# A change to a kernel

A Trainium2 kernel in raw Bass. Each change is traced through the code before it is run; then its result is given, and at the end why.

## The inputs

From the reference program:

~~~python
D_MODEL = 1024
BATCH = 1
SEQ = 256
DEPTH = 2
CHUNK = 64
N_MIXERS = 2
N_HEADS = 16
HEAD_DIM = D_MODEL // N_HEADS
IDX_HEADS = 8
IDX_DIM = 64
TOPK_MAX = 256
Q_BLOCK = 128
ATTN_SPLITS = (D_MODEL, 2 * D_MODEL, 3 * D_MODEL,
               3 * D_MODEL + IDX_HEADS * IDX_DIM,
               3 * D_MODEL + IDX_HEADS * IDX_DIM + IDX_DIM)
ATTN_PROJ = 3 * D_MODEL + IDX_HEADS * IDX_DIM + IDX_DIM + IDX_HEADS
SSM_WIDTH = D_MODEL
SSM_GROUP = 16
SSM_GROUPS = SSM_WIDTH // SSM_GROUP
SSM_STATE = 64
SSM_GROUP_BLOCK = 16
D_FF = 2816
CONV_WIDTH = 3
EPS = 1e-6
kernel_name = 'hybrid_dsa_s5_convffn_adaln'
_drawn_inputs = setup_inputs
def setup_inputs(seed: int = 0) -> dict:
    key = jax.random.key(seed)
    ks = jax.random.split(key, 24)
    f32 = jnp.float32
    n_attn = (DEPTH + 1) // 2
    n_ssm = DEPTH // 2
    G, P, GS = SSM_GROUPS, SSM_STATE, SSM_GROUP
    def nrm(k, shape, std):
        return std * jax.random.normal(k, shape, f32)
    lam_im_base = math.pi * jnp.arange(P, dtype=f32)
    return {
        'x': nrm(ks[0], (BATCH, SEQ, D_MODEL), 1.0),
        'c': nrm(ks[1], (BATCH, D_MODEL), 1.0),
        'mod_w': nrm(ks[2], (DEPTH, D_MODEL, 6 * D_MODEL), 0.5 * D_MODEL ** -0.5),
        'mod_b': nrm(ks[3], (DEPTH, 6 * D_MODEL), 0.02),
        'norm_mix_g': 1.0 + nrm(ks[4], (DEPTH, D_MODEL), 0.02),
        'norm_ffn_g': 1.0 + nrm(ks[5], (DEPTH, D_MODEL), 0.02),
        'attn_w_in': nrm(ks[6], (n_attn, D_MODEL, ATTN_PROJ), D_MODEL ** -0.5),
        'attn_w_out': nrm(ks[7], (n_attn, D_MODEL, D_MODEL), D_MODEL ** -0.5),
        'ssm_w_in': nrm(ks[8], (n_ssm, D_MODEL, SSM_WIDTH), D_MODEL ** -0.5),
        'ssm_lam_re': -0.5 + nrm(ks[9], (n_ssm, G, P), 0.01),
        'ssm_lam_im': lam_im_base + nrm(ks[10], (n_ssm, G, P), 0.01),
        'ssm_log_dt': jax.random.uniform(ks[11], (n_ssm, G), f32,
                                         minval=math.log(1e-3), maxval=math.log(1e-1)),
        'ssm_b_re': nrm(ks[12], (n_ssm, G, P, GS), (2.0 * GS) ** -0.5),
        'ssm_b_im': nrm(ks[13], (n_ssm, G, P, GS), (2.0 * GS) ** -0.5),
        'ssm_c_re': nrm(ks[14], (n_ssm, G, GS, P), 0.5),
        'ssm_c_im': nrm(ks[15], (n_ssm, G, GS, P), 0.5),
        'ssm_d': nrm(ks[16], (n_ssm, G, GS), 1.0),
        'ssm_w_glu': nrm(ks[17], (n_ssm, SSM_WIDTH, 2 * D_MODEL), SSM_WIDTH ** -0.5),
        'ffn_w_up': nrm(ks[18], (DEPTH, D_MODEL, 2 * D_FF), D_MODEL ** -0.5),
        'ffn_conv_w': nrm(ks[19], (DEPTH, CONV_WIDTH, 2 * D_FF), CONV_WIDTH ** -0.5),
        'ffn_conv_b': nrm(ks[20], (DEPTH, 2 * D_FF), 0.02),
        'ffn_w_down': nrm(ks[21], (DEPTH, D_FF, D_MODEL), D_FF ** -0.5),
        'final_g': 1.0 + nrm(ks[22], (D_MODEL,), 0.02),
    }
def setup_inputs(seed=0):
    import zlib
    import numpy as np
    out = dict(_drawn_inputs(seed))
    spreads = {}
    factors = {'norm_mix_g': 2.717,
     'norm_ffn_g': 6.643,
     'ssm_lam_re': 200.0,
     'ffn_conv_b': 7.192,
     'final_g': 24.568,
     'ssm_lam_im': 64.0,
     'ssm_log_dt': 64.0,
     'ssm_b_re': 64.0,
     'ssm_b_im': 64.0,
     'ssm_c_re': 64.0,
     'ssm_c_im': 64.0}
    for name, (base, spread) in spreads.items():
        noise = np.random.default_rng([zlib.crc32(name.encode()), seed]).standard_normal(out[name].shape)
        drawn = base * np.exp(spread * noise) if base else spread * noise
        out[name] = __import__('jax').numpy.asarray(drawn.astype(out[name].dtype))
    for name, factor in factors.items():
        out[name] = (out[name] * factor).astype(out[name].dtype)
    return out
~~~

## The kernel

This version passes the check below. Parts that the changes do not touch are left out, as marked.

~~~python
from contextlib import ExitStack
import numpy as np
import concourse.bass as bass
from concourse import mybir
from concourse.bass import ds
F32 = mybir.dt.float32
F32R = mybir.dt.float32r
ALU = mybir.AluOpType
ACT = mybir.ActivationFunctionType
AX = mybir.AxisListType
P = 128
D = 1024
KT = D // P
T = 256
# ... lines 15 to 19 left out
FT = FF // P
EPS = 1e-6
RAW, SPL = 6, 3
N_IN = 30
# ... lines 24 to 28 left out
W_OUT = W_IN + N_IN
# ... lines 30 to 34 left out
S_KI, S_WI, S_QI, S_Q, S_K, S_V = 0, 1, 2, 6, 14, 22
CH = 6 * D // 512
MS = 4
C_PROJ, C_ATT, C_FFN = 4, 6, 14
# ... lines 39 to 46 left out
TAKEN = -3.3e38
# ... lines 48 to 51 left out
def build(nc, t):
    with ExitStack() as ctx:
        def sb(name, shape, dt=F32):
            return ctx.enter_context(nc.sbuf_tensor(name, shape, dt))
        def sem(name):
            return ctx.enter_context(nc.semaphore(name))
# ... lines 58 to 61 left out
        whi = sb("whi", [P, SPL, 1024], F32R)
        wlo = sb("wlo", [P, SPL, 1024], F32R)
# ... lines 64 to 69 left out
        arena = sb("arena", [P, 22528])
        ident = sb("ident", [P, P])
        ones = sb("ones", [P, P])
        craw = sb("craw", [P, KT])
        cond = sb("cond", [P, KT, 3])
        picks = sb("picks", [P, 2])
# ... lines 76 to 78 left out
        modb = sb("modb", [P, 2 * 48])
        gains = sb("gains", [P, 5, KT])
# ... lines 81 to 86 left out
        epsc = sb("epsc", [P, 1])
# ... lines 88 to 95 left out
        qkv = carve(cur, N_IN * T).rearrange("p (n t) -> p n t", n=N_IN)
        stage = carve(cur, 2 * 3 * T).rearrange("p (a n t) -> p a n t", a=2, n=3)
        rbuf = carve(cur, 8 * T).rearrange("p (b h t) -> p b h t", b=4, h=2)
        scr = carve(cur, 384)
# ... lines 100 to 104 left out
        max8 = carve(cur, 16).rearrange("p (q n) -> p q n", q=2)
# ... lines 106 to 139 left out
        qkv_f = arena[:, 0:N_IN * T]
# ... lines 141 to 148 left out
        up = ctx.enter_context(nc.psum_tensor("up", [P, 2, 512], F32))
        gv = ctx.enter_context(nc.psum_tensor("gv", [P, 512], F32))
        misc = ctx.enter_context(nc.psum_tensor("misc", [P, 512], F32))
# ... lines 152 to 155 left out
        early_in = sem("early_in")
# ... lines 157 to 163 left out
        hi_ready, lo_ready, slot_used = sem("hi_ready"), sem("lo_ready"), sem("slot_used")
        first_hi, first_lo, first_used = sem("first_hi"), sem("first_lo"), sem("first_used")
        ones_in = sem("ones_in")
# ... lines 167 to 170 left out
        mod_col = sem("mod_col")
        amul_ready = sem("amul_ready")
# ... lines 173 to 179 left out
        qkv_ready = sem("qkv_ready")
        idx_done, idx_relu, idx_acc = sem("idx_done"), sem("idx_relu"), sem("idx_acc")
        wit_ready = sem("wit_ready")
        sel = sem("sel")
# ... lines 184 to 204 left out
        idx_bank = [acc[:, 0, 0:T], acc[:, 1, 0:T], acc[:, 2, 0:T], acc[:, 3, 0:T], up[:, 0, 0:T], up[:, 1, 0:T]]
        block = ctx.enter_context(nc.Block())
        @block.sync
        def _(sp_):
            def load_w(n, i=0, free=True):
                if free:
                    sp_.wait_ge(lo_ready, n + RAW * i - RAW + 1)
                sp_.dma_start(raw[:, n % RAW, :], t["w"][n + RAW * i, :, :]).then_inc(w_loaded[n % RAW], 16)
            def load_m(c, i=0):
                for s in range(MS):
                    if not (isinstance(c, int) and isinstance(i, int) and c + i == 0):
                        sp_.wait_ge(mod_used, (c + i - 1) * MS + s + 1)
                    sp_.dma_start(mraw[:, s, :], t["mw"][(c + i) * MS + s, :, :]).then_inc(m_loaded[s], 16)
            def load_half(n, h):
                sp_.dma_start(raw_half[:, n, h, :], t["w"][n, :, 512 * h:512 * h + 512]).then_inc(
                    (w_first, w_loaded)[h][n], 16)
            def load_early(c):
                for s in range((c - 1) * MS, c * MS):
# ... lines 223 to 233 stand in the diff
            load_early(2)
            load_early(3)
            for n in range(RAW):
                load_half(n, 1)
            for dst, name in ((conv[:], "conv"), (dcol[:], "dcol"), (slope[:], "slope"), (ndist, "ndist")):
                sp_.dma_start(dst, t[name]).then_inc(small_in, 16)
            load_m(4)
            with sp_.Fori(0, 4) as i:
                for n in range(RAW, 2 * RAW):
# ... lines 243 to 245 left out
            def load_att(c, i=0):
                for s in range(MS):
                    sp_.wait_ge(mod_used, (c - 2 + 2 * i) * MS + s + 1)
                    sp_.dma_start(mslot[c % 2][s], t["mw"][(c + 2 * i) * MS + s, :, :]).then_inc((m_loaded, m_odd)[c % 2][s], 16)
            with sp_.Fori(0, 3) as i:
# ... lines 251 to 255 left out
            with sp_.Fori(0, 9) as i:
                for n in range(W_FFN0 + RAW, W_FFN0 + 2 * RAW):
                    load_w(n, i)
                load_m(C_FFN + 1, i)
# ... lines 260 to 265 left out
            with sp_.Fori(0, loops) as i:
# ... lines 267 to 270 left out
            for m in range(KT):
                sp_.wait_ge(fin_ready, m + 1)
                sp_.dma_start(t["out"][:, m, :], tmp[:, m, :]).then_inc(out_done, 16)
            sp_.wait_ge(out_done, 16 * KT)
        @block.tensor
        def _(pe):
            def three(out, n, cols, xh, xl, first, last, skip=False):
                w_h, w_l = whi[:, n % SPL, cols:cols + P], wlo[:, n % SPL, cols:cols + P]
# ... lines 279 to 281 left out
            def project(out, n, i=0, phase=None):
                pe.wait_ge(lo_ready, n + RAW * i + 1)
                for k in range(KT):
                    if phase is not None:
                        pe.wait_ge(act_lo, KT * phase + k + 1)
                    mm = three(out, n, k * P, hh[:, k, :], hl[:, k, :], k == 0, k == KT - 1)
                mm.then_inc(slot_used, 1)
            def gemv(c, i=0, slots=range(MS)):
                odd = c % 2
                if c >= 2 and not odd and slots[0] == 0:
                    pe.wait_ge(gm_ready, c // 2 + i)
                for s in slots:
                    src = mraw[:, s, :]
                    if c >= C_FFN:
                        pe.wait_ge(m_loaded[s], 16 * (c - C_FFN // 2 + 2 * i))
                    elif c == 0:
                        pe.wait_ge(m_loaded[s], 16)
                    elif c < 4:
                        src = early[:, (c - 1) * MS + s, :]
                        pe.wait_ge(m_early[(c - 1) * MS + s], 16)
                    elif not odd:
                        pe.wait_ge(m_loaded[s], 16 * (c // 2 + i))
                    else:
                        src = mslot[1][s]
                        pe.wait_ge(m_odd[s], 16 * ((c - 3) // 2 + i))
                    for kk in range(2):
                        k = 2 * s + kk
                        j = k % 4
                        mm = pe.matmul(gv[32 * j:32 * j + 2, :], cond[:, k, 1 - odd:3 - odd],
                                       src[:, kk * 512:kk * 512 + 512], start=(k < 4 and not odd),
                                       stop=(k >= 4 and odd == 1), skip_group_check=True)
                    mm.then_inc(mod_used, 1)
            def columns(pair, i=0):
                pe.wait_ge(gm_ready, pair + i + 1)
                if pair:
                    pe.wait_ge(mod_col, pair + i)
                for q in range(4):
                    mm = pe.matmul(misc[:, 2 * q:2 * q + 2], gm[:, q * P:(q + 1) * P], picks[:], start=True, stop=True)
# ... lines 320 to 322 left out
            def part(out, n, tiles, phase):
                pe.wait_ge(lo_ready, n + 1)
                for k in tiles:
                    pe.wait_ge(act_lo, KT * phase + k + 1)
                    mm = three(out, n, k * P, hh[:, k, :], hl[:, k, :], k == 0, k == KT - 1, skip=True)
                    if k == KT - 1:
                        mm.then_inc(slot_used, 1)
            def project_two(outs, n, phase, opened=False, tiles=range(KT)):
                pe.wait_ge(lo_ready, n + 2)
                for k in tiles:
                    pe.wait_ge(act_lo, KT * phase + k + 1)
                    for j in range(2):
                        mm = three(outs[j], n + j, k * P, hh[:, k, :], hl[:, k, :], k == 0 and not opened,
                                   k == KT - 1, skip=True)
                        if k == KT - 1:
                            mm.then_inc(slot_used, 1)
            def norm(n, pairs, spread, meanwhile=None):
                if pairs:
                    pe.wait_ge(gm_ready, pairs)
                for k in range(KT):
                    pe.wait_ge(sq_ready, KT * n + k + 1)
                    mm = pe.matmul(gv[32 * (k % 4):32 * (k % 4) + 1, 0:T], ones[:, 0:1], tmp[:, k, :],
# ... lines 345 to 347 left out
                if pairs:
                    pe.wait_ge(mod_col, pairs)
                for h in range(2):
                    mm = pe.matmul(misc[:, 8 + h:9 + h], gm[:, h * P:(h + 1) * P], picks[:, 0:1], start=True, stop=True)
# ... lines 352 to 356 left out
            def spread_root(n, spread):
                for h in range(2):
                    pe.wait_ge(diag_ready, 2 * n + h + 1)
                    mm = pe.matmul(spread[:, h * P:(h + 1) * P], ones[:], diag[:, h, :], start=True, stop=True)
                mm.then_inc(rstd_ready, 1)
            def half(n, h):
                pe.wait_ge((first_lo, lo_ready)[h], n + 1)
                for kk in range(4):
                    k = 4 * h + kk
                    pe.wait_ge(act_lo, k + 1)
                    w_h, w_l = whi_half[:, n, kk * P:(kk + 1) * P], wlo_half[:, n, kk * P:(kk + 1) * P]
                    pe.matmul(idx_bank[n], w_h, hh[:, k, :], start=(k == 0), stop=False, skip_group_check=True)
                    pe.matmul(idx_bank[n], w_h, hl[:, k, :], start=False, stop=False, skip_group_check=True)
                    mm = pe.matmul(idx_bank[n], w_l, hh[:, k, :], start=False, stop=(k == KT - 1), skip_group_check=True)
                mm.then_inc((first_used, slot_used)[h], 1)
            pe.wait_ge(set_up, 4)
            pe.wait_ge(ones_in, 16 * N_ONES)
            norm(0, 0, None)
            pe.wait_ge(cond_ready, 1)
            gemv(0)
# ... lines 377 to 414 stand in the diff
                pe.wait_ge(stage_ready, 6 if isinstance(p, int) and p < 2 else 3 * (p + 1))
                if not (isinstance(p, int) and p < 2):
                    pe.wait_ge(v_ready, p - 1)
                for e in range(2):
                    r = HD * e
                    pe.matmul(acc[:, 2 * a + e, 0:T], stage[r:r + HD, a, 0, P:T], stage[r:r + HD, a, 1, :],
                              start=True, stop=True)
                    pe.matmul(acc[:, 2 * a + e, T:T + P], stage[r:r + HD, a, 0, 0:P], stage[r:r + HD, a, 1, 0:P],
                              start=True, stop=True)
                for kt in range(2):
                    mm = pe.transpose(acc[:, 2 * a + kt, 384:512], stage[:, a, 2, kt * P:(kt + 1) * P], ident[:])
                mm.then_inc(s_done, 1)
            def turn(p, a):
                pe.wait_ge(p_ready, 4 * (p + 1))
                pe.wait_ge(act_lo, KT + p)
                for e in range(2):
                    for b, src in ((0, T), (1, 0), (2, P)):
                        mm = pe.transpose(up[:, e, b * P:(b + 1) * P], sp[:, a, e, src:src + P], ident[:])
                mm.then_inc(tr_done, 1)
            def values(p, a):
                pe.wait_ge(tr_out, p + 1)
                pe.wait_ge(v_ready, p + 1)
                for e in range(2):
                    rows = slice(HD * e, HD * e + HD)
                    v0, v1 = vsb[:, a, 0, rows], vsb[:, a, 1, rows]
                    pe.matmul(up[rows, 0, 384:512], v0, pt[:, a, e, 0:P], start=True, stop=True)
                    pe.matmul(up[rows, 1, 384:512], v0, pt[:, a, e, P:2 * P], start=True, stop=False)
                    mm = pe.matmul(up[rows, 1, 384:512], v1, pt[:, a, e, 2 * P:3 * P], start=False, stop=True)
# ... lines 443 to 445 left out
            gemv(C_ATT)
            gemv(C_ATT + 1)
# ... lines 448 to 451 left out
            gemv(C_ATT + 2)
            with pe.Fori(0, 2) as i:
                for h in range(2):
                    scores(2 * i + 3 + h, (1 + h) % 2)
                    turn(2 * i + 1 + h, (1 + h) % 2)
                    if h == 0:
                        gemv(C_ATT + 3, i, range(2))
# ... lines 459 to 461 left out
                    if h == 0:
                        gemv(C_ATT + 3, i, range(2, MS))
                    else:
                        gemv(C_ATT + 4, i)
            for p in range(5, PAIRS):
# ... lines 467 to 477 left out
                if p + 2 < PAIRS:
                    gemv(C_ATT + p + 2)
            part(acc[:, 1, 0:T], W_OUT + 1, range(4, 6), 1)
            project_two((acc[:, 0, 0:T], acc[:, 1, 0:T]), W_OUT, 1, tiles=range(6, KT))
            for m in range(2, KT):
                if m >= 4:
                    pe.wait_ge(x_upd, m - 3)
                project(acc[:, m % 4, 0:T], W_OUT + m)
            norm(1, C_FFN // 2, misc[:, T:2 * T])
            def ffn_phase(layer, base, phase):
                def up_step(par, n_v, i=0):
                    project(up[:, par, 0:T], n_v, i)
                    project(up[:, par, T:2 * T], n_v + 1, i)
                def down_step(par, n, i, s, last=False):
# ... lines 492 to 498 left out
                    mm.then_inc(slot_used, 1)
                for bank in (acc[:, 0, :], acc[:, 1, :], acc[:, 2, :], acc[:, 3, :], up[:, 0, :]):
                    open_bank(bank)
                project_two((up[:, 0, 0:T], up[:, 0, T:2 * T]), base, phase, opened=True)
# ... lines 503 to 511 left out
                if layer == 0:
                    with pe.Fori(0, 5) as i:
                        gemv(C_FFN, i)
                        two_steps(2 * i)
                        gemv(C_FFN + 1, i)
                        two_steps(2 * i + 1, i)
                else:
                    with pe.Fori(0, 10) as i:
# ... lines 520 to 523 left out
            def lag_kernels(mts):
                for mt in mts:
                    for q in range(4):
                        pair = mt * 4 + q
                        for r in range(2):
                            mm = pe.matmul(up[32 * q:32 * q + 32, mt // 4, (mt % 4) * P:(mt % 4 + 1) * P],
# ... lines 530 to 534 left out
            norm(2, CH, misc[:, T:2 * T], lambda: lag_kernels(range(5, KT - 1)))
            lag_kernels(range(KT - 1, KT)).then_inc(k_done, 1)
            def transpose_b(mt):
# ... lines 538 to 540 left out
                for r, bank in ((0, gv), (1, misc)):
                    for q in range(4):
                        mm = pe.transpose(bank[:, q * P:(q + 1) * P], bpow_r[:, r, (4 * mt + q) * P:(4 * mt + q + 1) * P],
                                          ident[:])
                mm.then_inc(bt_done, 1)
            def stack_u(mt):
                pe.wait_ge(u_ready, mt + 1)
                for q in range(4):
                    for l in range(LCH):
                        mm = pe.matmul(acc[32 * l:32 * l + 32, mt % 2, T + q * NJ:T + (q + 1) * NJ],
                                       ident[:, 32 * q:32 * q + 32], u[:, mt, :, l], start=True, stop=True)
# ... lines 552 to 564 left out
            def lags(mt):
# ... lines 566 to 569 left out
                y = up[:, mt % 2, 0:T].rearrange("p (j l) -> p j l", l=LCH)
# ... lines 571 to 573 left out
            def emit(mt):
# ... lines 575 to 577 left out
                y = up[:, mt % 2, 0:T].rearrange("p (j l) -> p j l", l=LCH)
# ... lines 579 to 586 left out
            for m in range(KT + 2):
                if m < KT:
# ... lines 589 to 592 left out
                    elif m > 1:
                        project(acc[:, m % 2, 0:T], W_SIN + m)
# ... lines 595 to 607 left out
            for m in range(KT):
                for g in range(2):
# ... lines 610 to 616 left out
                    elif m > 0:
                        project(acc[:, 2 * (m % 2) + g, 0:T], W_GLU + 2 * m + g)
            pe.wait_ge(set_up, 5)
            norm(3, CH, misc[:, T:2 * T])
            ffn_phase(1, W_FFN1, 5)
            norm(4, CH, misc[:, T:2 * T])
        @block.scalar
        def _(act):
            def split_hi(n, i=0, ring=True):
                act.wait_ge(w_loaded[n % RAW], 16 * (n // RAW + 1 + i))
                if ring:
                    act.wait_ge(slot_used, n + RAW * i - SPL + 1)
                act.activation(whi[:, n % SPL, :], raw[:, n % RAW, :], ACT.Copy).then_inc(hi_ready, 1)
            def row_out(pair, i=0):
                act.wait_ge(mod_used, 2 * MS * (pair + i + 1))
                if pair:
                    act.wait_ge(cols_done, pair + i)
                act.activation(gm[:], gv[:], ACT.Copy).then_inc(gm_ready, 1)
            def load_m(c, i=0):
                for s in range(MS):
                    act.dma_start(mslot[c % 2][s], t["mw"][(c + i) * MS + s, :, :]).then_inc((m_loaded, m_odd)[c % 2][s], 16)
# ... lines 638 to 644 left out
            def root(norm):
# ... lines 646 to 648 left out
                act.activation(gm[:, 0:T], gv[:, 0:T], ACT.Copy).then_inc(sum_row, 1)
                act.wait_ge(csum, norm + 1)
                act.activation(rt[:], misc[:, 8:10], ACT.Sqrt, scale=1.0 / D, bias=epsc[:, 0:1]).then_inc(rt_ready, 1)
            def fetch_root():
                act.activation(idle[:], epsc[:], ACT.Sqrt)
# ... lines 654 to 658 left out
            for dst, name in ((prm[:, 0:PRM_IN, :], "prm"), (jrow[:], "jrow")):
                act.dma_start(dst, t[name]).then_inc(prm_in, 16)
# ... lines 661 to 668 left out
            act.wait_ge(ones_in, 16 * N_ONES)
# ... lines 670 to 673 left out
            def first_half(n, h):
                act.wait_ge((w_first, w_loaded)[h][n], 16)
                if h:
                    act.wait_ge(first_used, n + 1)
                act.activation(whi_half[:, n, :], raw_half[:, n, h, :], ACT.Copy).then_inc((first_hi, hi_ready)[h], 1)
# ... lines 679 to 683 left out
            row_out(0)
            first_half(0, 0)
            first_half(1, 0)
            act.wait_ge(mod_col, 1)
            for k in range(4):
                first_in(k)
            for n in range(2, RAW):
                first_half(n, 0)
            row_out(1)
            first_half(0, 1)
            first_half(1, 1)
            act.wait_ge(mod_col, 2)
            for k in range(4, KT):
                first_in(k)
            for n in range(2, RAW):
                first_half(n, 1)
            for n in range(RAW):
                act.wait_ge(slot_used, n + 1)
                act.activation(qkv[:, n, :], idx_bank[n], ACT.Copy).then_inc(qkv_ready, 1)
                if n % 2:
                    act.wait_ge(w_loaded[n // 2], 16 * 2)
                    act.activation(whi[:, n // 2, :], raw[:, n // 2, :], ACT.Copy).then_inc(hi_ready, 1)
                if n == 3:
                    act.wait_ge(act_lo, KT)
# ... lines 708 to 728 stand in the diff
                    act.activation(sp[:, a, e, 0:T], sp[:, a, e, 0:T], ACT.Exp, bias=nmx[:, a, e:e + 1],
                                   accum_out=rs[:, a, e:e + 1]).then_inc(exp_done, 1)
                    act.activation(sp[:, a, e, T:T + P], sp[:, a, e, T:T + P], ACT.Exp,
                                   bias=nmx[:, a, 2 + e:3 + e], accum_out=rs[:, a, 2 + e:3 + e]).then_inc(exp_done, 1)
            def turned_out(p, a):
                act.wait_ge(tr_done, p + 1)
                act.activation(pt[:, a, :, :], up[:, :, 0:384], ACT.Copy).then_inc(tr_out, 1)
                act.wait_ge(pv_done, p + 1)
                act.activation(hh_f[:, ds(p * T, T)].rearrange("p (b t) -> p b t", b=2), up[:, :, 384:512],
                               ACT.Copy).then_inc(act_hi, 1)
            act.activation(idle[:], epsc[:], ACT.Exp)
            exps(0, 0)
            exps(1, 1)
            row_out(C_ATT // 2)
            turned_out(0, 0)
            with act.Fori(0, 2) as i:
                for h in range(2):
                    exps(2 * i + 2 + h, h % 2)
                    if h:
                        row_out(C_ATT // 2 + 1, i)
                    turned_out(2 * i + 1 + h, (1 + h) % 2)
            for p in range(5, PAIRS):
                if p + 1 < PAIRS:
                    exps(p + 1, (p + 1) % 2)
                if p == 6:
                    row_out((C_ATT + p) // 2)
                turned_out(p, p % 2)
            fetch_root()
            for m in range(KT):
                if m < KT - 1:
                    split_hi(W_OUT + m + SPL)
                square(1, m)
            root(1)
            split_hi(W_FFN0 + 2)
            norm_hi(1, 2, 24)
            def ffn_phase(layer, base):
                def chain_a(par, s, need):
                    act.wait_ge(slot_used, need)
                    for e in range(2):
                        act.activation(cb[:, par, e, :], up[:, par, e * T:(e + 1) * T], ACT.Identity,
                                       scale=conv[:, layer, 2, ds(s + e * FT, 1)],
                                       bias=conv[:, layer, 3, ds(s + e * FT, 1)]).then_inc(tap, 1)
                def chain_b(par, s, cnt, down_used=None):
# ... lines 772 to 774 left out
                    if down_used is not None:
                        act.wait_ge(slot_used, down_used)
                    act.activation(ah[:, par, :], ab[:, par, :], ACT.Copy).then_inc(a_hi, 1)
                off = FT * layer
                def step(h, s, c, i=0, extra=None):
                    chain_a(h, s, c + RAW * i)
                    if extra is not None:
                        row_out(C_FFN // 2, extra)
                    if c + 2 < N_SLOTS:
                        split_hi(c + 2, i)
                    chain_b(h, s, off + s, c + 1 + RAW * i)
                    if c + 4 < base + N_FFN:
                        split_hi(c + 3, i)
                        split_hi(c + 4, i)
                split_hi(base + 3)
                chain_a(0, 0, base + 2)
                split_hi(base + 4)
                chain_b(0, 0, off)
                split_hi(base + 5)
                chain_a(1, 1, base + 4)
                split_hi(base + 6)
                chain_b(1, 1, off + 1)
                split_hi(base + 7)
# ... lines 798 to 800 left out
                if layer == 0:
                    with act.Fori(0, 4) as i:
# ... lines 803 to 805 left out
                else:
                    with act.Fori(0, 9) as i:
# ... lines 808 to 812 left out
            split_hi(W_SIN)
# ... lines 814 to 816 left out
            split_hi(W_SIN + 1)
            split_hi(W_SIN + 2)
            root(2)
            norm_hi(2, 3, 56)
            def lags_out():
                act.wait_ge(k_done, 1)
                act.wait_ge(kz, 1)
                for q in (1, 3):
                    rows = slice(32 * q, 32 * q + 32)
                    act.activation(kbd[rows, :, :, 32 * q:32 * q + 32],
                                   up[rows, :, :].rearrange("p b (m l n) -> p (b m) l n", m=4, l=LCH),
                                   ACT.Copy).then_inc(k_out, 1)
# ... lines 829 to 831 left out
            def hi(mt):
                act.wait_ge(yg_ready, mt + 1)
                act.activation(hh[:, mt, :], yg[:, mt, :], ACT.Copy).then_inc(act_hi, 1)
            for m in range(KT + 2):
                if m < KT:
                    act.wait_ge(slot_used, W_SIN + m + 1)
                    act.activation(ffn[:, m * T:(m + 1) * T], acc[:, m % 2, 0:T], ACT.Copy).then_inc(u_ready, 1)
                    split_hi(W_SIN + m + SPL)
                    act.wait_ge(bt_done, m + 1)
                    act.activation(bpow_r[:, 0, m * 512:(m + 1) * 512], gv[:], ACT.Copy).then_inc(bt_act, 1)
# ... lines 842 to 844 left out
                    act.activation(ust[:, m % 2, :, :].rearrange("p q j -> p (q j)"), acc[:, m % 2, T:2 * T],
                                   ACT.Copy).then_inc(st_ready, 1)
# ... lines 847 to 855 left out
            for m in range(KT):
                split_hi(W_GLU + 2 * m + SPL)
                act.wait_ge(slot_used, W_GLU + 2 * m + 1)
# ... lines 859 to 861 left out
                if m < KT - 1:
                    split_hi(W_GLU + 2 * m + 1 + SPL)
# ... lines 864 to 868 left out
            split_hi(W_FFN1 + 2)
# ... lines 870 to 876 left out
        def _(dve):
            def split_lo(n, i=0):
                dve.wait_ge(hi_ready, n + RAW * i + 1)
                dve.tensor_tensor(wlo[:, n % SPL, :], raw[:, n % RAW, :], whi[:, n % SPL, :].bitcast(F32),
                                  ALU.subtract).then_inc(lo_ready, 1)
            def col_out(pair, i=0):
                dve.wait_ge(cols_done, pair + i + 1)
                dve.tensor_tensor(modc[:, ds(8 * (pair + i), 8)].rearrange("p (e q) -> p q e", e=2),
                                  misc[:, 0:8].rearrange("p (q e) -> p q e", e=2),
                                  modb[:, ds(8 * (pair + i), 8)].rearrange("p (e q) -> p q e", e=2),
                                  ALU.add).then_inc(mod_col, 1)
            def scale_columns(norm, sc):
                dve.wait_ge(mod_col, (sc + 8) // 8)
                dve.scalar_tensor_tensor(amul[:, norm, :], modc[:, sc:sc + KT], 1.0, gains[:, norm, :],
                                         ALU.add, ALU.mult).then_inc(amul_ready, 1)
            def normalise(norm):
# ... lines 893 to 895 left out
                for h in range(2):
                    dve.tensor_scalar(diag[:, h, :], ident[:], rt[:, h:h + 1], None, ALU.mult).then_inc(diag_ready, 1)
            def scaled(norm, k, spread=misc[:, T:2 * T]):
                dve.scalar_tensor_tensor(tmp[:, k, :], x[:, k, :], amul[:, norm, k:k + 1], spread,
                                         ALU.mult, ALU.mult).then_inc(hp_ready, 1)
# ... lines 901 to 904 left out
            def norm_out(norm, phase, sh, third=None):
                dve.wait_ge(amul_ready, norm + 2)
                dve.wait_ge(rstd_ready, norm + 1)
                scaled(norm, 0)
                scaled(norm, 1)
                for k in range(KT):
                    low_in(k, phase, sh)
                    if k + 2 < KT:
                        scaled(norm, k + 2)
                    if k == 3 and third is not None:
                        split_lo(third)
# ... lines 916 to 927 left out
            for dst, quarter in (("t2", 0.0), ("t3", 0.25)):
                step(dve.tensor_scalar(pr("t1"), pr("th"), 1.0 / TWO_PI, quarter, ALU.mult, ALU.add))
                step(dve.tensor_scalar(pr("t1"), pr("t1"), ROUND, -ROUND, ALU.add, ALU.add))
                step(dve.scalar_tensor_tensor(pr(dst), pr("t1"), -C1, pr("th"), ALU.mult, ALU.add))
                step(dve.scalar_tensor_tensor(pr(dst), pr("t1"), -C2, pr(dst), ALU.mult, ALU.add))
                if quarter:
                    step(dve.tensor_scalar(pr("t1"), pr("t1"), -C3, TWO_PI / 4, ALU.mult, ALU.add))
                    step(dve.tensor_tensor(pr(dst), pr(dst), pr("t1"), ALU.add))
                else:
                    step(dve.scalar_tensor_tensor(pr(dst), pr("t1"), -C3, pr(dst), ALU.mult, ALU.add))
# ... lines 938 to 971 left out
            dve.wait_ge(ones_in, 16 * N_ONES)
            normalise(0)
            tab_step(dve.tensor_tensor(ang, pr("frac").unsqueeze(2).broadcast_to(shape),
                                       jrow[:].unsqueeze(1).broadcast_to(shape), ALU.mult))
            tab_step(dve.tensor_scalar(tsin, turns, ROUND, -ROUND, ALU.add, ALU.add))
            tab_step(dve.tensor_tensor(tsin, turns, tsin, ALU.subtract))
            def first_half(n, h):
                dve.wait_ge((first_hi, hi_ready)[h], n + 1)
                dve.tensor_tensor(wlo_half[:, n, :], raw_half[:, n, h, :], whi_half[:, n, :].bitcast(F32),
                                  ALU.subtract).then_inc((first_lo, lo_ready)[h], 1)
            def first_scale(h):
# ... lines 983 to 991 stand in the diff
                dve.scalar_tensor_tensor(hl[:, k, :], tmp[:, k, :], modc[:, sh:sh + 1],
# ... lines 993 to 998 stand in the diff
                    assert np_[0] == PRM_STEPS
                    tab_step(dve.tensor_scalar(turns, turns, 0.25, None, ALU.add))
# ... lines 1001 to 1013 stand in the diff
                if n == RAW + 1:
                    tab_step(dve.tensor_tensor(tcos, turns, tcos, ALU.subtract))
                    assert tabs[0] == TAB_STEPS
            dve.wait_ge(idx_done, 1)
# ... lines 1018 to 1023 stand in the diff
                    r = rbuf[:, h % 4, h // 4, 0:keys]
                    out = scr[:, off:off + keys]
                    if h == 0:
                        dve.tensor_scalar(out, r, wit[:, qt, h:h + 1], None, ALU.mult).then_inc(idx_acc, 1)
# ... lines 1028 to 1050 stand in the diff
            dve.tensor_scalar(msk, scr, TAKEN, MASKED, ALU.not_equal, ALU.mult).then_inc(sel, 1)
            dve.wait_ge(sel, 35)
            dve.wait_ge(small_in, 16 * N_SMALL)
            def masked(p, a):
                for e in range(2):
                    dve.scalar_tensor_tensor(bm[:, a, e, :], ndist, slope[:, ds(2 * p + e, 1)], msk,
                                             ALU.mult, ALU.add).then_inc(bias_ready, 1)
                dve.wait_ge(s_done, p + 1)
                if not (isinstance(p, int) and p < 2):
# ... lines 1060 to 1080 left out
            def out_low(p):
                dve.wait_ge(act_hi, KT + p + 1)
                dve.tensor_tensor(hl_f[:, ds(p * T, T)].rearrange("p (b t) -> p b t", b=2), up[:, :, 384:512],
                                  hh_f[:, ds(p * T, T)].bitcast(F32).rearrange("p (b t) -> p b t", b=2),
# ... lines 1085 to 1090 left out
            split_lo(N_IN + SPL - 1)
# ... lines 1092 to 1095 left out
            col_out(C_ATT // 2)
            with dve.Fori(0, 2) as i:
                for h in range(2):
# ... lines 1099 to 1102 left out
                    if h:
                        col_out(C_ATT // 2 + 1, i)
            for p in range(6, PAIRS):
# ... lines 1106 to 1111 left out
                if p == 7:
                    col_out((C_ATT + p - 1) // 2)
            out_low(PAIRS - 1)
            scale_columns(1, 32)
            dve.wait_ge(mod_col, CH // 2)
# ... lines 1117 to 1119 left out
            for m in range(KT):
                dve.wait_ge(slot_used, W_OUT + m + 1)
                residual(acc[:, m % 4, 0:T], m, 16)
                if m < KT - 1:
                    split_lo(W_OUT + m + SPL)
            normalise(1)
            norm_out(1, 2, 24, W_FFN0 + 2)
            def ffn_phase(layer, base):
                def conv_rest(par, s, cnt):
                    dve.wait_ge(tap, 2 * (cnt + 1))
                    for back in range(2):
                        for e in range(2):
                            if back:
                                dve.wait_ge(conv_s, 4 * cnt + e + 1)
                            w = conv[:, layer, 1 - back, ds(s + e * FT, 1)]
                            dve.scalar_tensor_tensor(cb[:, par, e, 1 + back:T], up[:, par, e * T:e * T + T - 1 - back], w,
# ... lines 1136 to 1143 left out
                off = FT * layer
                def step(h, s, c, i=0, extra=None):
                    conv_rest(h, s, off + s)
                    if c + 2 < N_SLOTS:
                        split_lo(c + 2, i)
                    gate(h, off + s)
                    low(h, off + s)
                    if extra is not None:
                        col_out(C_FFN // 2, extra)
                    if c + 4 < base + N_FFN:
                        split_lo(c + 3, i)
                        split_lo(c + 4, i)
                split_lo(base + 3)
                conv_rest(0, 0, off)
                split_lo(base + 4)
                gate(0, off)
                low(0, off)
                split_lo(base + 5)
                conv_rest(1, 1, off + 1)
                split_lo(base + 6)
                gate(1, off + 1)
                low(1, off + 1)
                split_lo(base + 7)
# ... lines 1167 to 1169 left out
                if layer == 0:
                    with dve.Fori(0, 4) as i:
# ... lines 1172 to 1174 left out
                else:
                    with dve.Fori(0, 9) as i:
# ... lines 1177 to 1179 left out
                if layer == 0:
                    split_lo(W_SIN)
                for k in range(KT):
                    if k < KT - 2:
                        dve.wait_ge(fold_done, 3 * layer + k // 2 + 1)
                    else:
                        dve.wait_ge(slot_used, base + N_FFN)
# ... lines 1187 to 1190 left out
            split_lo(W_SIN + 1)
            split_lo(W_SIN + 2)
            normalise(2)
            norm_out(2, 3, 56)
            def lags_out():
                dve.wait_ge(k_done, 1)
                dve.wait_ge(kz, 1)
                for q in (0, 2):
                    rows = slice(32 * q, 32 * q + 32)
                    dve.tensor_copy(kbd[rows, :, :, 32 * q:32 * q + 32],
                                    up[rows, :, :].rearrange("p b (m l n) -> p (b m) l n", m=4, l=LCH)).then_inc(k_out, 1)
# ... lines 1202 to 1223 left out
            def skip(mt):
# ... lines 1225 to 1227 left out
                dve.scalar_tensor_tensor(yv[:, mt % 2, :], ffn[:, mt * T:(mt + 1) * T], dcol[:, mt:mt + 1],
                                         up[:, mt % 2, 0:T], ALU.mult, ALU.add).then_inc(yv_ready, 1)
# ... lines 1230 to 1233 left out
            for m in range(KT + 2):
                if m < KT:
                    if m:
                        split_lo(W_SIN + m + SPL)
                    dve.wait_ge(bt_done, m + 1)
                    dve.tensor_copy(bpow_r[:, 1, m * 512:(m + 1) * 512], misc[:]).then_inc(bt_dve, 1)
                    if m == 0:
                        split_lo(W_SIN + SPL)
# ... lines 1242 to 1257 left out
            for m in range(KT):
                split_lo(W_GLU + 2 * m + SPL)
                dve.wait_ge(sig_ready, m + 1)
                dve.wait_ge(slot_used, W_GLU + 2 * m + 2)
# ... lines 1262 to 1265 left out
                if m < KT - 1:
                    split_lo(W_GLU + 2 * m + 1 + SPL)
            normalise(3)
            norm_out(3, 5, 48 + 24, W_FFN1 + 2)
            ffn_phase(1, W_FFN1)
            normalise(4)
            dve.wait_ge(rstd_ready, 5)
            for k in range(KT):
                dve.scalar_tensor_tensor(tmp[:, k, :], x[:, k, :], gains[:, 4, k:k + 1], misc[:, T:2 * T],
# ... lines 1275 to 1280 stand in the diff
                    pool.tensor_copy(stage[:, a, j, :], qkv[:, s + a, :]).then_inc(stage_ready, 1)
            pool.wait_ge(qkv_ready, N_IN)
            with pool.Fori(1, PAIRS // 2) as i:
                for a in range(2):
                    pool.wait_ge(s_done, 2 * i + a - 1)
                    for j, s in enumerate((S_Q, S_K, S_V)):
                        pool.tensor_copy(stage[:, a, j, :], qkv_f[:, ds((s + a + 2 * i) * T, T)]).then_inc(stage_ready, 1)
            cnt = [0]
            def step(ins):
# ... lines 1290 to 1303 left out
            def times(dst, src, re, im, minus_im):
# ... lines 1305 to 1310 left out
                step(pool.tensor_tensor(dst[:, 0], w3(t1), w3(t2), ops[0]))
# ... lines 1312 to 1316 left out
                step(pool.tensor_tensor(dst[:, 1], w3(t1), w3(t2), ops[1]))
# ... lines 1318 to 1362 left out
def _ffn_weights(up, down):
    u, d = _weights(up), down.reshape(FT, P, D)
# ... lines 1365 to 1379 left out
def layout(i):
# ... lines 1381 to 1388 left out
    stream = [*_weights(w_first), *_weights(i["attn_w_out"][0]),
# ... lines 1390 to 1402 left out
    return {
        "w": np.stack(stream),
# ... lines 1405 to 1407 left out
        "modb": _columns(mod_b).reshape(P, 96),
        "ident": np.eye(P, dtype=f),
        "ones": np.ones((P, P), f),
        "picks": np.stack([np.arange(P) % 32 == 0, np.arange(P) % 32 == 1], axis=1).astype(f),
# ... lines 1412 to 1414 left out
        "gains": _columns(np.stack([i["norm_mix_g"][0], i["norm_ffn_g"][0], i["norm_mix_g"][1], i["norm_ffn_g"][1],
# ... lines 1416 to 1419 left out
        "epsc": np.full((P, 1), EPS, f),
# ... lines 1421 to 1441 left out
~~~

## The check

Each version is built for the chip and then run in the instruction-level simulator with its race detector on. The run must end, and the outputs must be finite and agree with the reference within bounds. A version can fail by a data race, a semaphore race, a deadlock, NaN or inf, wrong values, a read of memory that it has not written, or a refusal by the build. The simulator fills memory that was never written with NaN and refuses most reads of bytes that still belong to an earlier tile.

## Change 1, to the kernel above

~~~diff
--- before.py
+++ after.py
@@ -223,11 +223,7 @@
                     sp_.dma_start(early[:, s, :], t["mw"][MS + s, :, :]).then_inc(m_early[s], 16)
             for k in range(0, KT, 2):
                 sp_.dma_start(x[:, k:k + 2, :], t["x"][:, k:k + 2, :]).then_inc(x_in, 16)
-            for dst, name in ((ones[:], "ones"), (epsc[:], "epsc"), (picks[:], "picks"), (ident[:], "ident")):
-                sp_.dma_start(dst, t[name]).then_inc(ones_in, 16)
             load_m(0)
-            for dst, name in ((modb[:], "modb"), (gains[:], "gains")):
-                sp_.dma_start(dst, t[name]).then_inc(early_in, 16)
             load_early(1)
             for n in range(RAW):
                 load_half(n, 0)
@@ -377,38 +373,51 @@
             spread_root(0, misc[:, T:2 * T])
             gemv(1)
             columns(0)
-            for n in range(RAW):
-                half(n, 0)
+            half(0, 0)
             pe.wait_ge(gm_ready, 1)
             gemv(2)
+            half(1, 0)
+            half(2, 0)
             gemv(3)
+            half(3, 0)
             pe.wait_ge(hp_ready, 4)
             columns(1)
+            half(4, 0)
+            half(5, 0)
             for n in range(RAW):
                 half(n, 1)
                 if n == 3:
                     gemv(C_PROJ)
-            pe.wait_ge(mod_col, C_PROJ // 2)
-            pe.wait_ge(qkv_ready, RAW)
-            for qt in range(2):
-                mm = pe.transpose(misc[:, qt * P:(qt + 1) * P], qkv[:, S_WI, qt * P:(qt + 1) * P], ident[:])
-            mm.then_inc(idx_done, 1)
-            for step, (qt, keys) in enumerate(((1, T), (0, P))):
-                if step:
-                    gemv(C_PROJ + 1)
-                    pe.wait_ge(idx_relu, 1)
+            def score(step, qt, keys):
                 for h in range(IH):
                     r = HD * (h % 2)
                     mm = pe.matmul(acc[:, h % 4, (h // 4) * T:(h // 4) * T + keys],
                                    qkv[r:r + HD, S_QI + h // 2, qt * P:(qt + 1) * P], qkv[r:r + HD, S_KI, 0:keys],
                                    start=True, stop=True)
                 mm.then_inc(idx_done, 1)
+            def stream(n, i=0):
+                pe.wait_ge(qkv_ready, n - 1 + RAW * i)
+                project(up[:, n % 2, 0:T], n, i)
+            stream(6)
+            pe.wait_ge(mod_col, C_PROJ // 2)
+            pe.wait_ge(qkv_ready, RAW)
+            for qt in range(2):
+                mm = pe.transpose(misc[:, qt * P:(qt + 1) * P], qkv[:, S_WI, qt * P:(qt + 1) * P], ident[:])
+            mm.then_inc(idx_done, 1)
+            score(0, 1, T)
+            stream(7)
+            pe.wait_ge(idx_relu, 1)
+            score(1, 0, P)
+            stream(8)
+            gemv(C_PROJ + 1)
+            stream(9)
+            stream(10)
             pe.wait_ge(wit_ready, 1)
             columns(C_PROJ // 2)
-            with pe.Fori(1, N_IN // RAW) as i:
+            stream(11)
+            with pe.Fori(2, N_IN // RAW) as i:
                 for n in range(RAW):
-                    pe.wait_ge(qkv_ready, n - 1 + RAW * i)
-                    project(up[:, n % 2, 0:T], n, i)
+                    stream(n, i)
             pe.wait_ge(idx_relu, 2)
             pe.wait_ge(qkv_ready, N_IN)
             def scores(p, a):
@@ -708,21 +717,31 @@
                     load_m(C_PROJ + 1)
                     act.wait_ge(mod_used, MS * (C_PROJ + 1))
                     load_m(C_PROJ + 2)
-            for step, keys in enumerate((T, P)):
+            def tile_out(n, i=0):
+                act.wait_ge(slot_used, n + RAW * i + 1)
+                act.activation(qkv_f[:, ds((n + RAW * i) * T, T)], up[:, n % 2, 0:T], ACT.Copy).then_inc(qkv_ready, 1)
+                split_hi(n + SPL, i)
+            def relus(step, keys):
                 act.wait_ge(idx_done, step + 2)
                 if step:
-                    row_out(C_PROJ // 2)
-                    load_m(C_PROJ + 3)
                     act.wait_ge(idx_acc, 8)
                 act.activation(rbuf[:, :, :, 0:keys], acc[:].rearrange("p b (h t) -> p b h t", h=2)[:, :, :, 0:keys],
                                ACT.Relu, scale=HD ** -0.5).then_inc(idx_relu, 1)
+            tile_out(6)
+            relus(0, T)
+            tile_out(7)
+            tile_out(8)
+            relus(1, P)
+            row_out(C_PROJ // 2)
+            load_m(C_PROJ + 3)
+            tile_out(9)
+            tile_out(10)
             act.wait_ge(tab_arg, TAB_STEPS)
             act.activation(tab, tab, ACT.Sin, scale=TWO_PI * (1 - 2 ** -23)).then_inc(tab_ready, 1)
-            with act.Fori(1, N_IN // RAW) as i:
+            tile_out(11)
+            with act.Fori(2, N_IN // RAW) as i:
                 for n in range(RAW):
-                    act.wait_ge(slot_used, n + RAW * i + 1)
-                    act.activation(qkv_f[:, ds((n + RAW * i) * T, T)], up[:, n % 2, 0:T], ACT.Copy).then_inc(qkv_ready, 1)
-                    split_hi(n + SPL, i)
+                    tile_out(n, i)
             def exps(p, a):
                 act.wait_ge(mx_ready, 2 * (p + 1))
                 for e in range(2):
@@ -983,9 +1002,6 @@
                 dve.wait_ge(mod_col, h + 1)
                 dve.scalar_tensor_tensor(amul[:, 0, 4 * h:4 * h + 4], modc[:, 8 * h:8 * h + 4], 1.0,
                                          gains[:, 0, 4 * h:4 * h + 4], ALU.add, ALU.mult).then_inc(amul_ready, 1)
-                dve.wait_ge(amul_ready, h + 1)
-                for k in range(4 * h, 4 * h + 4):
-                    scaled(0, k)
             def first_low(k):
                 sh = 4 + k if k < 4 else 8 + k
                 dve.wait_ge(act_hi, k + 1)
@@ -993,6 +1009,9 @@
                                          hh[:, k, :].bitcast(F32), ALU.add, ALU.subtract).then_inc(act_lo, 1)
             dve.wait_ge(early_in, 16 * N_EARLY)
             dve.wait_ge(rstd_ready, 1)
+            def first_scaled(k):
+                dve.wait_ge(amul_ready, k // 4 + 1)
+                scaled(0, k)
             for h in range(2):
                 if h:
                     coefficients()
@@ -1001,13 +1020,13 @@
                     tab_step(dve.tensor_scalar(tcos, turns, ROUND, -ROUND, ALU.add, ALU.add))
                 col_out(h)
                 first_scale(h)
+                first_scaled(4 * h)
                 first_half(0, h)
                 first_low(4 * h)
-                first_low(4 * h + 1)
-                first_half(1, h)
-                first_low(4 * h + 2)
-                first_low(4 * h + 3)
-                for n in range(2, RAW):
+                for k in range(4 * h + 1, 4 * h + 4):
+                    first_scaled(k)
+                    first_low(k)
+                for n in range(1, RAW):
                     first_half(n, h)
             for n in range(RAW, RAW + SPL):
                 split_lo(n)
@@ -1018,6 +1037,7 @@
             dve.tensor_scalar(wit, misc[:, 0:T].rearrange("p (q n) -> p q n", q=2)[:, :, 0:IH], float(IH) ** -0.5, None,
                               ALU.mult).then_inc(wit_ready, 1)
             dve.wait_ge(wit_ready, 1)
+            split_lo(9)
             for step, (qt, keys, off) in enumerate(((1, T, 0), (0, P, T))):
                 dve.wait_ge(idx_relu, step + 1)
                 for h in range(IH):
@@ -1028,23 +1048,40 @@
                     else:
                         dve.wait_ge(idx_acc, step * 8 + h)
                         dve.scalar_tensor_tensor(out, r, wit[:, qt, h:h + 1], out, ALU.mult, ALU.add).then_inc(idx_acc, 1)
-            col_out(C_PROJ // 2)
+                split_lo(10 + step)
             dve.wait_ge(idx_acc, 16)
             dve.memset(scr[0:64, 192:256], NEG).then_inc(sel, 1)
             dve.memset(scr[0:64, T + 64:T + P], NEG).then_inc(sel, 1)
             dve.wait_ge(sel, 2)
+            def last_round(i, n):
+                dve.wait_ge(sel, 2 + 8 * (i - 1) + 2 * n)
+            def top_round(n):
+                for qt, off, keys in ((0, 0, T), (1, T, P)):
+                    sc = scr[:, off:off + keys]
+                    if n % 2 == 0:
+                        dve.max(max8[:, qt, :], sc).then_inc(sel, 1)
+                    else:
+                        dve.match_replace(sc, max8[:, qt, :], sc, TAKEN).then_inc(sel, 1)
+            split_lo(12)
+            last_round(1, 0)
+            top_round(0)
+            split_lo(13)
+            last_round(1, 1)
+            top_round(1)
+            col_out(C_PROJ // 2)
+            last_round(1, 2)
+            top_round(2)
+            split_lo(14)
+            last_round(1, 3)
+            top_round(3)
             def top_k(i, slots):
                 for n in slots:
                     if n < 4:
-                        dve.wait_ge(sel, 2 + 8 * (i - 1) + 2 * n)
+                        last_round(i, n)
                     split_lo(n + SPL, i)
-                    for qt, off, keys in ((0, 0, T), (1, T, P)):
-                        sc = scr[:, off:off + keys]
-                        if n in (0, 2):
-                            dve.max(max8[:, qt, :], sc).then_inc(sel, 1)
-                        if n in (1, 3):
-                            dve.match_replace(sc, max8[:, qt, :], sc, TAKEN).then_inc(sel, 1)
-            with dve.Fori(1, N_IN // RAW - 1) as i:
+                    if n < 4:
+                        top_round(n)
+            with dve.Fori(2, N_IN // RAW - 1) as i:
                 top_k(i, range(RAW))
             top_k(N_IN // RAW - 1, range(RAW - 1))
             dve.wait_ge(sel, 34)
@@ -1275,6 +1312,10 @@
                                          ALU.mult, ALU.mult).then_inc(fin_ready, 1)
         @block.gpsimd
         def _(pool):
+            for dst, name in ((ones[:], "ones"), (epsc[:], "epsc"), (picks[:], "picks"), (ident[:], "ident")):
+                pool.dma_start(dst, t[name]).then_inc(ones_in, 16)
+            for dst, name in ((modb[:], "modb"), (gains[:], "gains")):
+                pool.dma_start(dst, t[name]).then_inc(early_in, 16)
             for j, s in enumerate((S_Q, S_K, S_V)):
                 for a in range(2):
                     pool.wait_ge(qkv_ready, s + a + 1)
~~~

### Trace

1. The diff, hunk by hunk.
 - Sync: the loads of `ones`, `epsc`, `picks`, `ident` (`ones_in`) and of `modb`, `gains` (`early_in`) leave this queue.
 - PE: `half(n, 0)` is interleaved with `gemv(2)`, `gemv(3)` and `columns(1)`. Tiles 6 to 11 leave the Fori, which now starts at 2, and mix with the index scores. Banks: acc, up, gv, misc.
 - ACT: `tile_out(6..11)` mixes with the relus, `row_out(2)`, `load_m(7)` and Sin.
 - DVE, start: `scaled(0, k)` moves into `first_scaled`, and the `first_half` order changes.
 - DVE, index: `split_lo(9..14)` and the first top-k rounds leave the loop; `col_out(2)` moves. Semaphores: lo_ready, sel, mod_col.
 - Pool: the six loads are issued here first.

2. Moved loads. Who writes `ones`, `epsc`, `picks`, `ident`, `modb`, `gains` before use? The Pool queue, ahead of its first `qkv_ready` wait, so nothing blocks it. Consumers wait on totals, `ones_in >= 16 * N_ONES` and `early_in >= 16 * N_EARLY`, with no partial count, so arrival order is irrelevant. They are plain copies to SBUF, legal on that queue; the Trainium skill gives 16 per DMA there too. Whether other loads share `early_in` is left out.

3. DVE start, h=0. `col_out(0)`, `first_scale(0)` (amul_ready 1), then `first_scaled(0)` waits amul_ready 1, so the wait deleted from `first_scale` reappears here. `first_half(0, 0)` waits first_hi 1, which ACT gives before its mod_col wait. `first_low(0)` waits act_hi 1. Could this lock? ACT's `first_in(0)` must run after hp_ready 1 only. Its body is left out; the printed per-k counts (`act_hi, k + 1`, hp_ready one per `scaled`) fit one per k. Then k=1..3 alternate and `first_half(1..5, 0)` follow. ACT issues first_hi 1 and 2 before `first_in`, and 3 to 6 after it, so no cycle shows in the printed lines.

4. Is misc overwritten while `scaled` reads its upper half? `columns(0)` writes the same bank, but `col_out(0)` waits cols_done 1 before `scaled(0, 0)`. `columns(1)` still follows `pe.wait_ge(hp_ready, 4)`, after `scaled(0, 3)`. For h=1, `col_out(1)` waits cols_done 2 before `scaled(0, 4)`. The next misc write is the S_WI transposes behind `qkv_ready, RAW`; that needs `half(n, 1)`, hence act_lo 8, hence `first_low(7)` after `scaled(0, 7)`. The bank is ordered.

5. PE start. `half(0, 0)` needs first_lo 1 and act_lo 1 to 4. `gemv(2)` has gm_ready 1, so gv is free. `half(1, 0)` and `half(2, 0)` need first_lo 2 and 3, then `gemv(3)` brings mod_used to 16. ACT's `row_out(1)` waits that 16, after issuing first_hi 6, so `half(2, 0)` cannot wait on it. `columns(1)` waits gm_ready 2 and mod_col 1. `half(4, 0)` and `half(5, 0)` need only first_lo 5 and 6, given before DVE's `col_out(1)`. ACT's `first_half(n, 1)` waits first_used n+1, which keeps each half slot until read. Accumulation in `idx_bank[n]` stays open across gemv, but that is in gv, another bank; its has_written bits are untouched.

6. Hand-over to tiles. After the six halves slot_used = 6; ACT's copies give qkv_ready 6 and hi_ready 9; DVE's `split_lo(6..8)` give lo_ready 9. `stream(6)` waits qkv_ready 5, so up[:, 0] (idx_bank[4]) has been read, and lo_ready 7. It leaves slot_used 7. Transposes then give idx_done 1, and `score(0, 1, T)` gives idx_done 2 after qkv_ready 6, so acc is free.

7. Tiles 7 to 9. `stream(7)` waits qkv_ready 6 and lo_ready 8. `tile_out(6)` waits slot_used 7, writes qkv tile 6 (qkv_ready 7), then `split_hi(9)` waits w_loaded[3] 32 and slot_used 7: weight 6 is done with slot 0. `relus(0, T)` waits idx_done 2. PE's idx_relu 1 wait precedes `score(1, 0, P)`, so acc is not overwritten early. `stream(8)` needs qkv_ready 7 and lo_ready 9. `tile_out(7)` and `tile_out(8)` follow slot_used 8 and 9. `relus(1, P)` waits idx_done 3 and idx_acc 8. Does DVE reach idx_acc 8? It passes idx_done 1, wit_ready 1 and `split_lo(9)` (hi_ready 10, from `tile_out(6)`), then idx_relu 1. It does.

8. Tiles 9 to 11. DVE's `split_lo(10)` needs hi_ready 11 from `tile_out(7)`, ahead of relu 2 on ACT. `gemv(5)` makes mod_used 24, before `stream(9)`, so `row_out(2)` (24, cols_done 2) passes before `tile_out(9)`. `stream(9)` needs lo_ready 10 and qkv_ready 8; `stream(10)` lo_ready 11 and qkv_ready 9. `columns(2)` needs wit_ready 1, gm_ready 3, mod_col 2. `stream(11)` needs qkv_ready 10 and lo_ready 12, from `split_lo(11)` after idx_relu 2. ACT's tab_arg wait depends on DVE's steps before idx_done. `tile_out(11)` then sees slot_used 12. `load_m(7)` follows mod_used 24, so `gemv(5)` has read mslot[1].

9. Top-k. sel 2 after the memsets. Round 0 waits 2, leaves 4; round 1 waits 4, leaves 6; round 2: 6 to 8; round 3: 8 to 10. `top_k(2, ...)` opens with 2 + 8 = 10. The middle trip i=3 starts at 18, the last i=4 at 26 and ends at 34, the printed `sel, 34`. Splits: 12, 13, 14 by hand (hi_ready 13, 14, 15 from `tile_out(9)`, `tile_out(10)`, `tile_out(11)`), then 15 to 20, 21 to 26, 27 to 31, then `split_lo(N_IN + SPL - 1)` = 32. None is missed or doubled.

10. Does `col_out(2)` in the middle lock? It waits cols_done 3; PE gets there after `stream(10)` with lo_ready 11, given earlier. The next misc user, `columns(3)`, waits mod_col 3. `gemv(6)` waits gm_ready 3, so gv is safe from ACT's read.

11. Loop entry at i=2. `stream(0, 2)`: qkv_ready 11, lo_ready 13, up[:, 0]; parity matches 12. `split_hi(3, 2)` waits w_loaded[3] 48: loads 3, 9, 15. Sync's reload of slot 3 for 15 needs lo_ready 10. The last trip i=4, n=5 is tile 29 with lo_ready 30.

12. Aliases. Tiles 6 to 10 are now written before Sin. Could tab lie under them? Pool's printed steps come after `qkv_ready, N_IN`, which suggests the tables outlive all tiles. The scratch views `ang` and `turns` are left out, as is any aliasing of `early`; no printed line shows an overlap.

13. Forecast: each moved read has its wait, counts join the loops at 12, 10 and 34, and no cycle appears. The riskiest new access is `stream(8)` writing up[:, 0] amid index work; `pe.wait_ge(qkv_ready, n - 1 + RAW * i)` = 7 closes it. The remaining risk is the unseen `first_in` and the arena views. A pass is expected.

Verdict before the run: it passes the check (chance of passing: 81 in 100).

### Result

The version passed the check.

## Why change 1 passed

A near version failed with a data race:

~~~text
RaceCondition: Single-core race (core 0)
READ(arena) without proper synchronization with prior op WRITE(arena) which is Activation instruction #56, but this READ is only synchronized with Activation instructions through #55.
Prior Instruction I-4154 : ACT Activation wait:S[slot_used]>=6 out=[dt.float32@arena_set+1280:[[22528, 128], [1, 256]]] in=[dt.float32@up_set+512:[[1024, 128], [1, 256]], 0, 1, 0] func=ActivationFunctionType.Copy  update:S[qkv_ready]++1
[cut]
~~~

From that version to this one:

~~~diff
--- before.py
+++ after.py
@@ -401,4 +401,5 @@
             stream(6)
             pe.wait_ge(mod_col, C_PROJ // 2)
+            pe.wait_ge(qkv_ready, RAW)
             for qt in range(2):
                 mm = pe.transpose(misc[:, qt * P:(qt + 1) * P], qkv[:, S_WI, qt * P:(qt + 1) * P], ident[:])
@@ -1053,6 +1054,7 @@
             dve.memset(scr[0:64, T + 64:T + P], NEG).then_inc(sel, 1)
             dve.wait_ge(sel, 2)
-            def top_round(i, n):
+            def last_round(i, n):
                 dve.wait_ge(sel, 2 + 8 * (i - 1) + 2 * n)
+            def top_round(n):
                 for qt, off, keys in ((0, 0, T), (1, T, P)):
                     sc = scr[:, off:off + keys]
@@ -1062,16 +1064,22 @@
                         dve.match_replace(sc, max8[:, qt, :], sc, TAKEN).then_inc(sel, 1)
             split_lo(12)
-            top_round(1, 0)
+            last_round(1, 0)
+            top_round(0)
             split_lo(13)
-            top_round(1, 1)
+            last_round(1, 1)
+            top_round(1)
             col_out(C_PROJ // 2)
-            top_round(1, 2)
+            last_round(1, 2)
+            top_round(2)
             split_lo(14)
-            top_round(1, 3)
+            last_round(1, 3)
+            top_round(3)
             def top_k(i, slots):
                 for n in slots:
+                    if n < 4:
+                        last_round(i, n)
                     split_lo(n + SPL, i)
                     if n < 4:
-                        top_round(i, n)
+                        top_round(n)
             with dve.Fori(2, N_IN // RAW - 1) as i:
                 top_k(i, range(RAW))
~~~

The place easiest to break is the first index score. `score(0, 1, T)` reads `qkv[r:r + HD, S_QI + h // 2, ...]`: with `S_QI` = 2, heads 6 and 7 read tile 5, the last of the six ACT copies. Just before it, `stream(6)` waits only `qkv_ready, n - 1 + RAW * i` = 5, enough for its own bank `up[:, 0]` (`idx_bank[4]`). Its `lo_ready` 7 adds nothing: `split_lo(6)` needs `hi_ready` 7, given after the copy of tile 1.

The line that holds is `pe.wait_ge(qkv_ready, RAW)` after `stream(6)`. It orders all six copies before the scores.

The near version lacked it. Its message names the prior write as the ACT copy I-4154 at `arena_set+1280` = 5 * 256, tile 5, read from `up_set+512` (`idx_bank[5]`) and waiting `slot_used` 6. The read was ordered only through the previous Activation, #55. The reader is not named; it is likely the matmul of head 6. The transposes read `S_WI` = 1, already covered by a count of 5.

The rule, from the message: a read by another engine must be ordered after the write by a wait that covers that write itself, not only the instructions before it.

On a chip. No chip run of this version is shown, and a pass in the simulator leaves that open.

The trace in hindsight. The forecast was right. Step 6 decides it: after a `stream(6)` that needs only `qkv_ready` 5, it places the score "after qkv_ready 6". It uses that to free acc, and step 4 to order misc; neither says that heads 6 and 7 read tile 5, the read that the near version lost. Step 13 named `stream(8)` as riskiest instead. Steps 5 to 11 recount: `mod_used` 16 and 24, `hi_ready` 9, `sel` 10, 18, 26 and 34, splits through 32, `lo_ready` 30. Steps 3 (`first_in`), 2 (`N_ONES`, `N_EARLY`) and 12 (the arena views) rested on left-out lines; the pass settles those doubts for the checker.

To carry over. When one tile's work is moved ahead of a consumer of several tiles, check that the consumer still waits for the last tile it reads, since the moved work's own wait may count one fewer.
